# A change to a kernel

A Trainium2 kernel in Tile for eight cores. Each change is traced through the code before it is run; then its result is given, and at the end why.

## The inputs

From the reference program:

~~~python
D_MODEL = 4096
BATCH = 1
SEQ = 256
DEPTH = 1
D_MIX = D_MODEL
D_GLA = D_MIX // 2
D_S5 = D_MIX - D_GLA
GLA_HEADS = 4
GLA_DK_TOTAL = D_GLA // 2
GLA_DK = GLA_DK_TOTAL // GLA_HEADS
GLA_DV = D_GLA // GLA_HEADS
GLA_GATE_RANK = 16
GLA_GATE_TAU = 16.0
GLA_CHUNK = 64
S5_GROUP = 16
S5_GROUPS = D_S5 // S5_GROUP
S5_STATE = 64
S5_DT_MIN = 1e-3
S5_DT_MAX = 1e-1
DEEPNORM_ALPHA = (2.0 * DEPTH) ** 0.25
DEEPNORM_BETA = (8.0 * DEPTH) ** -0.25
NORM_EPS = 1e-5
SPLIT_IDX = (
    GLA_DK_TOTAL,
    2 * GLA_DK_TOTAL,
    2 * GLA_DK_TOTAL + D_GLA,
    2 * GLA_DK_TOTAL + D_GLA + GLA_GATE_RANK,
    2 * GLA_DK_TOTAL + 2 * D_GLA + GLA_GATE_RANK,
    2 * GLA_DK_TOTAL + 2 * D_GLA + GLA_GATE_RANK + D_S5,
)
D_IN = 2 * GLA_DK_TOTAL + 2 * D_GLA + GLA_GATE_RANK + 2 * D_S5
kernel_name = 'hymba_gla_s5_deepnorm_adaln'
_first_inputs = setup_float32
_narrow_inputs = setup_float32
~~~

The reference program's inputs, by name, type and shape, before any split over the cores:

~~~text
x: bfloat16 [1, 256, 4096]
c: bfloat16 [1, 4096]
w_ada: bfloat16 [1, 4096, 12288]
b_ada: bfloat16 [1, 12288]
w_in: bfloat16 [1, 4096, 10256]
w_gla_gate: bfloat16 [1, 16, 1024]
b_gla_gate: bfloat16 [1, 1024]
gla_norm_g: bfloat16 [1, 512]
s5_lambda_re: bfloat16 [1, 128, 64]
s5_lambda_im: bfloat16 [1, 128, 64]
s5_log_dt: bfloat16 [1, 128]
s5_b_re: bfloat16 [1, 128, 64, 16]
s5_b_im: bfloat16 [1, 128, 64, 16]
s5_c_re: bfloat16 [1, 128, 16, 64]
s5_c_im: bfloat16 [1, 128, 16, 64]
s5_d: bfloat16 [1, 2048]
w_glu: bfloat16 [1, 2048, 2048]
b_glu: bfloat16 [1, 2048]
w_out: bfloat16 [1, 4096, 4096]
ln_g: bfloat16 [1, 4096]
ln_b: bfloat16 [1, 4096]
~~~

## The kernel

This version passes the check below.

~~~python
import math
from concourse import mybir
import concourse.bass as bass
from concourse.libnrt import PhysicalAddress, get_dma_mask_from_physical
from concourse.replica_groups import logical_to_physical_core_id
BF = mybir.dt.bfloat16
F32 = mybir.dt.float32
ALU = mybir.AluOpType
ACT = mybir.ActivationFunctionType
ALL8 = ("core_a", "core_b", "hbm")
HEAD = ("core_a", "core_b")
ALPHA = 2.0 ** 0.25
EPS = 1e-5
TWO_PI = 2.0 * math.pi
C1 = 6.28125
C2 = TWO_PI - C1
MAGIC = 12582912.0
DEPTH = 3
def input_shard_spec():
    return {
        "x": (None, None, ALL8),
        "w_out": (None, None, ALL8),
        "w_glu": (None, None, ALL8),
        "b_glu": (None, ALL8),
        "ln_g": (None, ALL8),
        "ln_b": (None, ALL8),
        "s5_lambda_re": (None, ALL8, None),
        "s5_lambda_im": (None, ALL8, None),
        "s5_log_dt": (None, ALL8),
        "s5_b_re": (None, ALL8, None, None),
        "s5_b_im": (None, ALL8, None, None),
        "s5_c_re": (None, ALL8, None, None),
        "s5_c_im": (None, ALL8, None, None),
        "s5_d": (None, ALL8),
        "w_gla_gate": (None, None, HEAD),
        "b_gla_gate": (None, HEAD),
        "gla_norm_g": (None, "hbm"),
    }
def kernel(tc, ins, outs):
    nc = tc.nc
    V, S, G, PE, SP = nc.vector, nc.scalar, nc.gpsimd, nc.tensor, nc.sync
    out = outs[0]
    from contextlib import ExitStack
    ET = mybir.EngineType
    with ExitStack() as es:
        sb = es.enter_context(tc.sbuf_pool(name="sb", bufs=1))
        wp = es.enter_context(tc.sbuf_pool(name="wp", bufs=14))
        ps = es.enter_context(tc.psum_pool(name="ps", bufs=1))
        pscr = es.enter_context(tc.psum_pool(name="pscr", bufs=2))
        def T(shape, dt, name):
            return sb.tile(shape, dt, name=name)
        def bank(tag, dt=F32):
            n = 512 if dt == F32 else 1024
            return ps.tile([128, n], dt, name="pb_" + tag, tag=tag)
        def scr(dt=F32):
            n = 512 if dt == F32 else 1024
            return pscr.tile([128, n], dt, name="scr_" + ("f" if dt == F32 else "b"), tag="scr")
        xT_all = T([128, 8, 1088], BF, "xT_all")
        modA = [T([128, 8, 2], F32, f"modA{j}") for j in range(4)]
        qk2 = T([128, 2, 512], BF, "qk2")
        y_all = T([128, 8, 2, 256], BF, "y_all")
        ss_all = T([128, 8, 2], F32, "ss_all")
        st_all = [T([128, 8, 12], F32, f"st_all{t}") for t in range(2)]
        shared = [xT_all, *modA, qk2, y_all, ss_all, *st_all]
        xTf = xT_all[:]
        og_all = xTf[:, :, 0:512]
        os_all = xTf[:, :, 512:1024]
        og_v = og_all.rearrange("p r (a b) -> p r a b", a=2)
        os_v = os_all.rearrange("p r (a b) -> p r a b", a=2)
        yf = y_all[:].rearrange("p r a b -> p r (a b)")
        fin = [yf, og_all]
        NG = 4 + 10
        cc = es.enter_context(tc.collective(replica_groups=[list(range(8))],
                                            shared_outs=[t[:] for t in shared], sems=NG))
        sems = iter(cc.sems)
        es.enter_context(tc.manual_schedule(engines={ET.PE, ET.DVE, ET.Activation, ET.SP, ET.Pool}))
        def share(dst, src_ap):
            sem = next(sems)
            return sem, cc.remote_dma_broadcast_einops(dst, src_ap, remote_sem=sem, repeat="R p f -> S p R f"), dst
        def arrive(sem, inc, dst):
            cc.wait_inc(sem, inc, acquire=[dst])
        def gather(dst, src_ap, also=()):
            sem = next(sems)
            inc = cc.remote_dma_broadcast_einops(dst, src_ap, remote_sem=sem, repeat="R p f -> S p R f")
            cc.wait_inc(sem, inc, acquire=[dst, *also])
        def send(dst, src, sem, arm, to):
            node = arm.node_id_4
            dp = logical_to_physical_core_id(arm.logical - arm.logical % 8 + to, node)
            mask = get_dma_mask_from_physical(arm.pa.phys, dp)
            pa = PhysicalAddress.from_phys(dp)
            cc.remote_dma(dst, src, remote_sem=sem, pid=pa.pnc, routing_id=arm.pa.rid, dma_engine_mask=mask)
        def incoming(arm, frm):
            node = arm.node_id_4
            sp = logical_to_physical_core_id(arm.logical - arm.logical % 8 + frm, node)
            return get_dma_mask_from_physical(sp, arm.pa.phys).bit_count()
        def send_to_0(dst, src):
            sem = next(sems)
            for arm in tc.SwitchCoreId([ET.Pool], n=512):
                send(dst[:, arm.logical % 8, :], src, sem, arm, 0)
            return sem
        def arrive_at_0(pairs):
            for arm in tc.SwitchCoreId([ET.Pool], n=512):
                if arm.logical % 8 == 0:
                    for sem, dst in pairs:
                        cc.wait_inc(sem, sum(incoming(arm, q) for q in range(8)), acquire=[dst])
        loads = []
        def ld(o, i, depth=DEPTH):
            ld1(o, i, depth)
        def ld1(o, i, depth=DEPTH):
            bi = SP.dma_start(out=o, in_=i)
            if len(loads) >= depth:
                tc.add_manual_dep(bi.ins, loads[-depth].ins.name,
                                  mybir.DependencyInfo(mybir.DependencyClass.Sync, mybir.DependencyReason.DATA),
                                  reason="throttle")
            loads.append(bi)
            return bi
        ones_f = T([128, 128], F32, "ones_f")
        V.memset(ones_f[:], 1.0)
        ident_f = T([128, 128], F32, "ident_f")
        G.affine_select(out=ident_f[:], in_=ones_f[:], pattern=[[-1, 128]], compare_op=ALU.is_equal, fill=0.0,
                        base=0, channel_multiplier=1)
        ident = T([128, 128], BF, "ident")
        V.tensor_copy(ident[:], ident_f[:])
        ones_m = T([128, 128], BF, "ones_m")
        V.memset(ones_m[:], 1.0)
        ones_b = T([128, 1], BF, "ones_b")
        V.memset(ones_b[:], 1.0)
        w_ada, w_in, b_ada = ins["w_ada"], ins["w_in"], ins["b_ada"]
        ada_rows = w_ada[0].rearrange("(p k) n -> p k n", p=128)
        def load_ada(j, q):
            off = (pid // 4) * 4096 + (pid % 4) * 256 + 1024 * j
            t = wp.tile([128, 8, 256], BF, name="w")
            ld(t[:], ada_rows[:, 8 * q:8 * q + 8, bass.ds(off, 256)])
            return t
        def load_win(j, off, n, depth=DEPTH):
            t = wp.tile([128, 8, 256], BF, name="w")
            ld(t[:], w_in[0, 1024 * j:1024 * j + 1024, bass.ds(off, n)].rearrange("(k p) n -> p k n", p=128), depth)
            return t
        xN = T([128, 2, 512], BF, "xN")
        SP.dma_start(out=xN[:], in_=ins["x"][0].rearrange("(t p) d -> p t d", p=128))
        c_t = T([128, 32], BF, "c_t")
        SP.dma_start(out=c_t[:], in_=ins["c"][0].rearrange("(p k) -> p k", p=128))
        def load_glu(q):
            t = wp.tile([128, 8, 256], BF, name="w")
            ld(t[:], ins["w_glu"][0, 1024 * q:1024 * q + 1024, :].rearrange("(k p) n -> p k n", p=128))
            return t
        pid = SP.partition_id()
        OQK = (pid % 2) * 1024 + (pid // 2) * 256
        OV = 2048 + pid * 256
        OZG = 4112 + pid * 256
        OU = 4112 + 2048 + pid * 256
        OZS = 4112 + 4096 + pid * 256
        xTo = T([128, 1088], BF, "xTo")
        warm = T([128, 2], F32, "warm")
        S.activation(warm[:, 0:1], ones_f[:, 0:1], ACT.Tanh)
        prm = T([8, 3, 128], BF, "prm")
        ldt8 = T([8, 2], BF, "ldt8")
        b_t = T([128, 2, 8, 16], BF, "b_t")
        cn = T([128, 2, 2, 64], BF, "cn")
        bad = T([1, 4, 256], BF, "bad")
        ada_w = {0: [load_ada(0, 0)]}
        S.dma_start(out=prm[:, 0, :], in_=ins["s5_lambda_re"][0].rearrange("(j e) p -> j (e p)", e=2))
        S.dma_start(out=prm[:, 1, :], in_=ins["s5_lambda_im"][0].rearrange("(j e) p -> j (e p)", e=2))
        S.dma_start(out=ldt8[:], in_=ins["s5_log_dt"][0].rearrange("(j e) -> j e", e=2))
        ada_w[0].append(load_ada(0, 1))
        SP.dma_start(out=xTo[:, 1024:1088].rearrange("p (a n) -> p a n", a=4),
                     in_=w_in[0, bass.ds(pid * 512, 512), 4096:4112].rearrange("(a p) n -> p a n", p=128))
        S.dma_start(out=cn[:, 0], in_=ins["s5_c_re"][0].rearrange("(f g) h p -> (g h) f p", f=2))
        S.dma_start(out=cn[:, 1], in_=ins["s5_c_im"][0].rearrange("(f g) h p -> (g h) f p", f=2))
        ada_w[0].append(load_ada(0, 2))
        bsrc = b_ada[0].rearrange("(g j r n) -> g j r n", j=4, r=4, n=256)
        SP.dma_start(out=bad[:], in_=bsrc[bass.ds(pid // 4, 1), :, bass.ds(pid % 4, 1), :].rearrange("g j r n -> g j (r n)"))
        ada_w[0].append(load_ada(0, 3))
        win = {0: [load_win(0, OU, 256, 2)]}
        ada_w[1] = [load_ada(1, q) for q in range(2)]
        SP.dma_start(out=b_t[:, 0], in_=ins["s5_b_re"][0].rearrange("(j e) p h -> (e p) j h", e=2))
        SP.dma_start(out=b_t[:, 1], in_=ins["s5_b_im"][0].rearrange("(j e) p h -> (e p) j h", e=2))
        win[0].append(load_win(0, OQK, 256))
        col = T([128, 4, 2], BF, "col")
        for n, nm in enumerate(("s5_d", "b_glu", "b_gla_gate", "gla_norm_g")):
            SP.dma_start(out=col[:, n, :], in_=ins[nm][0].rearrange("(f q) -> q f", f=2))
        ada_w[1] += [load_ada(1, q) for q in range(2, 4)]
        win[0] += [load_win(0, o, 256) for o in (OV, OZG, OZS)]
        nvec = T([128, 32], F32, "nvec")
        G.iota(nvec[:], [[1, 32]], base=0, channel_multiplier=0, allow_small_or_imprecise_dtypes=True)
        s5o = {}
        for nm, shape in (("CA", [128, 2, 8, 9, 32]), ("KT", [128, 2, 8, 128])):
            s5o[nm] = T(shape, BF, nm)
            G.memset(s5o[nm][:], 0.0)
        wgg = T([128, 256], BF, "wgg")
        G.memset(wgg[:], 0.0)
        glT = T([128, 256], BF, "glT")
        G.memset(glT[:], 0.0)
        s5o["W"] = T([128, 2, 2, 8, 128], BF, "W")
        scz = T([128, 32, 32], BF, "scz")
        V.memset(scz[:], 0.0)
        mhalf = T([128, 8], F32, "mhalf")
        V.memset(mhalf[:], -0.5)
        m4 = T([128, 4], F32, "m4")
        V.memset(m4[:], 0.0)
        for j4 in range(4):
            V.memset(m4[32 * j4:32 * j4 + 32, j4:j4 + 1], 1.0)
        seg = T([128, 8, 64], F32, "seg")
        V.memset(seg[:], 1.0)
        V.memset(seg[:, :, 0:1], 0.0)
        def silu_parts(dst, z, tmp):
            S.activation(tmp, z, ACT.Tanh, scale=0.5)
            V.scalar_tensor_tensor(dst, tmp, 1.0, z, ALU.add, ALU.mult)
        ct = T([128, 32], F32, "ct")
        S.activation(ct[:], c_t[:], ACT.Tanh, scale=0.5)
        pt = scr(BF)
        ptv = pt[:].rearrange("p (a b) -> p a b", a=4)
        for i in range(4):
            for t in range(2):
                PE.transpose(ptv[:, i, 128 * t:128 * t + 128], xN[:, t, 128 * i:128 * i + 128], ident[:])
        V.tensor_copy(xTo[:, 0:1024], pt[:])
        sx = share(xTf, xTo[:])
        cf = T([128, 32], F32, "cf")
        V.tensor_scalar(cf[:], c_t[:], 0.5, None, ALU.mult)
        sc = T([128, 32], BF, "sc")
        V.scalar_tensor_tensor(sc[:], ct[:], 1.0, cf[:], ALU.add, ALU.mult)
        V.tensor_copy(scz[:, :, 0:1], sc[:].unsqueeze(2))
        hT = T([128, 32, 256], BF, "hT")
        xTv = [xT_all[:, kt // 4, 256 * (kt % 4):256 * (kt % 4) + 256] for kt in range(32)]
        gw = [xT_all[:, kt // 4, 1024 + 16 * (kt % 4):1040 + 16 * (kt % 4)] for kt in range(32)]
        prep_cm = tc.sbuf_pool(name="prep", bufs=1)
        prep_pool = prep_cm.__enter__()
        prep = s5_prep(tc, nc, T, prep_pool, scr, dict(prm=prm, ldt8=ldt8, b_t=b_t, cn=cn, ident=ident, ident_f=ident_f,
                                                       nvec=nvec, col=col, out=s5o))
        def step(n=1):
            for _ in range(n):
                next(prep, None)
        p_g = bank("b3")
        p_u = bank("b0")
        def warm_pe(n):
            for _ in range(n):
                PE.matmul(p_u[:], ones_m[:], xTo[:, 0:512], start=True, stop=True)
        def mod_out(j, pm):
            for ctile in range(2):
                PE.matmul(pm[:, ctile:ctile + 1], bad[:, j, 128 * ctile:128 * ctile + 128], ones_b[0:1, 0:1],
                          start=False, stop=True, skip_group_check=True)
            ms = T([128, 2], F32, f"ms{j}")
            S.copy(ms[:], pm)
            sm = share(modA[j][:], ms[:])
            if j == 0:
                arrive(*sx)
            arrive(*sm)
        def gemv0():
            pm = p_g[:, 256:258]
            for q in range(4):
                for k in range(8):
                    for ctile in range(2):
                        PE.matmul(pm[:, ctile:ctile + 1], ada_w[0][q][:, k, 128 * ctile:128 * ctile + 128],
                                  sc[:, 8 * q + k:8 * q + k + 1], start=(q == 0 and k == 0 and ctile == 0),
                                  stop=False, skip_group_check=True)
            mod_out(0, pm)
        rows = {}
        def gemv(j, qs):
            if 0 in qs:
                rows[j] = scr()
            for q in qs:
                for k in range(8):
                    i = 32 * (k % 4)
                    PE.matmul(rows[j][i:i + 32, 0:256], scz[:, 8 * q + k, :], ada_w[j][q][:, k, :],
                              start=(q == 0 and k < 4), stop=(q == 3 and k >= 4), skip_group_check=True,
                              tile_position=(0, i))
            if 3 in qs:
                rs = prep_pool.tile([128, 256], F32, name="mrow")
                S.copy(rs[:], rows[j][:, 0:256])
                rows[j] = rs
        def gemv_out(j):
            pm = p_g[:, 256 + 2 * j:258 + 2 * j]
            for ctile in range(2):
                PE.matmul(pm[:, ctile:ctile + 1], rows[j][:, 128 * ctile:128 * ctile + 128], ones_f[:, 0:1],
                          start=False, stop=False, skip_group_check=True)
            mod_out(j, pm)
        def make_h(j):
            s1 = T([128, 8], F32, f"s1_{j}")
            V.tensor_scalar(s1[:], modA[j][:, 4:8, :].rearrange("p r c -> p (r c)"), 1.0, None, ALU.add)
            sh = modA[j][:, 0:4, :].rearrange("p r c -> p (r c)")
            for i in range(8):
                kt = 8 * j + i
                if i % 2 == 1:
                    S.activation(hT[:, kt, :], xTv[kt], ACT.Identity, scale=s1[:, i:i + 1], bias=sh[:, i:i + 1])
                else:
                    V.tensor_scalar(hT[:, kt, :], xTv[kt], s1[:, i:i + 1], sh[:, i:i + 1], ALU.mult, ALU.add)
        p_qk = bank("b1")
        p_v = bank("b2")
        p_zg = bank("b4")
        p_zs = bank("b5")
        def acc_T(pb, w, j, ks=range(8)):
            pv = pb[:].rearrange("p (a b) -> p a b", a=2)
            for k in ks:
                kt = 8 * j + k
                for f in range(2):
                    PE.matmul(pv[:, f, :], w[:, k, 128 * f:128 * f + 128], hT[:, kt, :],
                              start=(kt == 0 and f == 0), stop=(kt == 31), skip_group_check=True)
        def acc_v(w, j, ks=range(8)):
            for k in ks:
                kt = 8 * j + k
                for t in range(2):
                    PE.matmul(p_v[:, 256 * t:256 * t + 256], hT[:, kt, 128 * t:128 * t + 128], w[:, k, :],
                              start=(kt == 0 and t == 0), stop=(kt == 31), skip_group_check=True)
        def acc_g(j):
            for kt in range(8 * j, 8 * j + 8):
                i = 32 * (kt % 4)
                PE.matmul(p_g[i:i + 16, 0:256], gw[kt], hT[:, kt, :], start=False, stop=(kt >= 28),
                          skip_group_check=True, tile_position=(0, i))
        step(2)
        gemv0()
        warm_pe(16)
        step(3)
        warm_pe(8)
        make_h(0)
        step(1)
        for i in range(4):
            SP.dma_start(out=wgg[32 * i:32 * i + 16, :], in_=ins["w_gla_gate"][0])
        win[1] = [load_win(1, OU, 256)]
        ada_w[2] = [load_ada(2, q) for q in range(2)]
        win[1].append(load_win(1, OQK, 256))
        ada_w[2] += [load_ada(2, q) for q in range(2, 4)]
        win[1] += [load_win(1, o, 256) for o in (OV, OZG, OZS)]
        badg = T([1, 512], BF, "badg")
        SP.dma_start(out=badg[:], in_=b_ada[0:1, bass.ds(pid * 512 + 8192, 512)])
        win[2] = [load_win(2, OU, 256)]
        ada_w[3] = [load_ada(3, q) for q in range(2)]
        win[2].append(load_win(2, OQK, 256))
        ada_w[3] += [load_ada(3, q) for q in range(2, 4)]
        win[2] += [load_win(2, o, 256) for o in (OV, OZG, OZS)]
        lnr = T([1, 2, 512], BF, "lnr")
        SP.dma_start(out=lnr[:, 0, :], in_=ins["ln_g"][0:1, :])
        SP.dma_start(out=lnr[:, 1, :], in_=ins["ln_b"][0:1, :])
        ones_r = T([1, 128], BF, "ones_r")
        V.memset(ones_r[:], 1.0)
        win[3] = [load_win(3, o, 256) for o in (OU, OQK, OV, OZG, OZS)]
        for j in range(3):
            wu, wqk, wv, wzg, wzs = win[j]
            acc_T(p_u, wu, j)
            acc_g(j)
            step()
            gemv(j + 1, range(0, 2))
            acc_T(p_qk, wqk, j)
            gemv(j + 1, range(2, 4))
            step()
            acc_v(wv, j, range(0, 4))
            gemv_out(j + 1)
            acc_v(wv, j, range(4, 8))
            step()
            make_h(j + 1)
            acc_T(p_zg, wzg, j)
            step()
            acc_T(p_zs, wzs, j)
        step(20)
        mask = T([128, 128], F32, "mask")
        G.affine_select(out=mask[:], in_=ones_f[:], pattern=[[1, 128]], compare_op=ALU.is_ge, fill=0.0,
                        base=0, channel_multiplier=-1)
        V.memset(mask[0:64, 64:128], 0.0)
        prep_cm.__exit__(None, None, None)
        s5 = s5o
        wo = []
        def load_wo(q):
            t = wp.tile([128, 8, 256], BF, name="w")
            tv = t[:].rearrange("p a b -> p (a b)").rearrange("p (a b) -> p a b", a=4)
            src = ins["w_out"][0, 512 * q:512 * q + 512, :].rearrange("(k p) n -> p k n", p=128)
            ld(tv, src)
            wo.append(tv)
        def load_gate(q):
            t = wp.tile([128, 8, 256], BF, name="w")
            tv = t[:].rearrange("p a b -> p (a b)").rearrange("p (a b) -> p a b", a=4)
            ld(tv, ada_rows[:, 4 * q:4 * q + 4, bass.ds(pid * 512 + 8192, 512)])
            return tv
        wgt = [load_gate(q) for q in range(4)]
        wgl = [load_glu(q) for q in range(2)]
        wgt += [load_gate(q) for q in range(4, 8)]
        for q in range(8):
            load_wo(q)
        late = es.enter_context(tc.sbuf_pool(name="late", bufs=1))
        rot = es.enter_context(tc.sbuf_pool(name="rot", bufs=8))
        def T(shape, dt, name):
            return late.tile(shape, dt, name=name)
        def X(name, shape=(128, 512)):
            return rot.tile(list(shape), F32, name=name, tag="x")
        wu, wqk, wv, wzg, wzs = win[3]
        acc_g(3)
        for i in range(4):
            S.copy(glT[32 * i:32 * i + 16, :], p_g[32 * i:32 * i + 16, 0:256])
        S.activation(warm[:, 0:1], mhalf[:, 0:1], ACT.Softplus)
        nbg = T([128, 2], F32, "nbg")
        V.tensor_scalar(nbg[:], s5["colf"][:, 2, :], -1.0, None, ALU.mult)
        acc_T(p_u, wu, 3)
        uT = T([128, 2, 256], BF, "uT")
        uTf = uT[:].rearrange("p a b -> p (a b)")
        V.tensor_copy(uTf, p_u[:])
        uz = T([128, 4, 512], BF, "uz")
        for j4 in range(4):
            V.tensor_scalar(uz[:, j4, :], uTf, m4[:, j4:j4 + 1], None, ALU.mult)
        pl = scr()
        for d in range(2):
            PE.matmul(pl[:, 256 * d:256 * d + 256], wgg[:, 128 * d:128 * d + 128], glT[:], start=(d == 0), stop=True,
                      skip_group_check=True)
        la = X("la")
        for d in range(2):
            S.activation(la[:, 256 * d:256 * d + 256], pl[:, 256 * d:256 * d + 256], ACT.Softplus, scale=-1.0,
                         bias=nbg[:, d:d + 1])
        acc_T(p_qk, wqk, 3)
        qks = T([128, 512], BF, "qks")
        V.tensor_copy(qks[:], p_qk[:])
        qsem = next(sems)
        for arm in tc.SwitchCoreId([ET.Pool], n=512):
            rank = arm.logical % 8
            for to in (rank, rank ^ 1):
                send(qk2[:, rank % 2, :], qks[:], qsem, arm, to)
            cc.wait_inc(qsem, incoming(arm, rank) + incoming(arm, rank ^ 1), acquire=[qk2[:]])
        bc = X("bc", [128, 8, 64])
        bcf = bc[:].rearrange("p a b -> p (a b)")
        V.tensor_tensor_scan(bcf, seg[:].rearrange("p a b -> p (a b)"), la[:], 0.0, ALU.mult, ALU.add)
        bd = X("bd", [128, 8, 64])
        V.tensor_tensor(bd[:], bc[:, :, 63:64].to_broadcast([128, 8, 64]), bc[:], ALU.subtract)
        eb = T([128, 512], F32, "eb")
        ei = T([128, 512], F32, "ei")
        ee = T([128, 512], F32, "ee")
        el = T([128, 8], F32, "el")
        S.activation(ei[:], bcf, ACT.Exp, scale=1.0 / 16)
        S.activation(eb[:], bcf, ACT.Exp, scale=-1.0 / 16)
        S.activation(ee[:], bd[:].rearrange("p a b -> p (a b)"), ACT.Exp, scale=-1.0 / 16)
        S.activation(el[:], bc[:, :, 63], ACT.Exp, scale=-1.0 / 16)
        P = bank("b0")
        Pv = P[:].rearrange("p (r j c) -> p r j c", r=2, j=8)
        first = True
        uzv = uz[:].rearrange("p j (f c s) -> p j f c s", f=2, s=8)
        for ft in range(2):
            for r in range(2):
                for s in range(8):
                    PE.matmul(Pv[:, r, 4 * ft:4 * ft + 4, :], s5["W"][:, ft, r, 7 - s, :], uzv[:, :, ft, :, s], start=first,
                              stop=(s == 7), skip_group_check=True)
                    first = False
        acc_v(wv, 3)
        vN = T([128, 2, 256], BF, "vN")
        S.copy(vN[:].rearrange("p a b -> p (a b)"), p_v[:])
        S.activation(warm[:, 1:2], el[:, 0:1], ACT.Gelu_apprx_tanh)
        Y = bank("b1")
        Yv = Y[:].rearrange("p (f c i) -> p f c i", f=2, c=32)
        uv = uT[:].rearrange("p f (c i) -> p f c i", i=8)
        first = True
        for ft in range(2):
            for tau in range(8):
                PE.matmul(Yv[:, ft, :, tau:8], s5["KT"][:, ft, tau, :], uv[:, ft, :, 0:8 - tau], start=first,
                          stop=False, skip_group_check=True)
                first = False
        cosb = s5["cosc"][:].unsqueeze(1).to_broadcast([128, 2, 256])
        Pf = P[:].rearrange("p (r n) -> p r n", r=2)
        t1 = X("s5t1", [128, 2, 256])
        t2 = X("s5t2", [128, 2, 256])
        sinc = s5["sinc"]
        V.tensor_tensor(t1[:], Pf, cosb, ALU.mult)
        V.tensor_tensor(t2[:, 0, :], Pf[:, 1, :], sinc[:], ALU.mult)
        V.tensor_tensor(t2[:, 1, :], Pf[:, 0, :], sinc[:], ALU.mult)
        V.tensor_tensor(t1[:, 0, :], t1[:, 0, :], t2[:, 0, :], ALU.add)
        V.tensor_tensor(t1[:, 1, :], t1[:, 1, :], t2[:, 1, :], ALU.subtract)
        R = X("s5R", [128, 2, 256])
        V.tensor_tensor_scan(R[:].rearrange("p r n -> p (r n)"), s5["dec"][:].rearrange("p r n -> p (r n)"),
                             t1[:].rearrange("p r n -> p (r n)"), 0.0, ALU.mult, ALU.add)
        t3 = X("s5t3", [128, 2, 256])
        V.tensor_tensor(t3[:], R[:], cosb, ALU.mult)
        V.tensor_tensor(t2[:, 0, :], R[:, 1, :], sinc[:], ALU.mult)
        V.tensor_tensor(t2[:, 1, :], R[:, 0, :], sinc[:], ALU.mult)
        St = T([128, 2, 8, 32], BF, "s5S")
        Sf = St[:].rearrange("p r j c -> p r (j c)")
        V.tensor_tensor(Sf[:, 0, :], t3[:, 0, :], t2[:, 0, :], ALU.subtract)
        V.tensor_tensor(Sf[:, 1, :], t3[:, 1, :], t2[:, 1, :], ALU.add)
        acc_T(p_zg, wzg, 3)
        for i in range(8):
            for j in range(8):
                ft, j4 = j // 4, j % 4
                for r in range(2):
                    PE.matmul(Yv[32 * j4:32 * j4 + 32, ft, 1:32, i], s5["CA"][:, r, j, i + 1, :], St[:, r, j, 0:31],
                              start=False, stop=(i == 7 and r == 1), skip_group_check=True,
                              tile_position=(0, 32 * j4))
        yT = T([128, 512], BF, "yT")
        S.activation(yT[:], Y[:], ACT.Gelu_apprx_tanh)
        gather(yf, yT[:], also=[og_all])
        pgt = bank("b3")
        def gate(qs):
            for q in qs:
                for k in range(4):
                    PE.matmul(pgt[32 * k:32 * k + 32, :], scz[:, 4 * q + k, :], wgt[q][:, k, :], start=(q == 0),
                              stop=(q == 7), skip_group_check=True, tile_position=(0, 32 * k))
        qd = T([128, 512], BF, "qd")
        ki = T([128, 512], BF, "ki")
        ke = T([128, 512], BF, "ke")
        V.tensor_tensor(ke[:], qk2[:, 1, :], ee[:], ALU.mult)
        V.tensor_tensor(ki[:], qk2[:, 1, :], ei[:], ALU.mult)
        V.scalar_tensor_tensor(qd[:], qk2[:, 0, :], 1.0 / 16, eb[:], ALU.mult, ALU.mult)
        pk = scr(BF)
        for t in range(2):
            for d in range(2):
                PE.transpose(pk[:, 256 * t + 128 * d:256 * t + 128 * d + 128], ke[:, 256 * d + 128 * t:256 * d + 128 * t + 128],
                             ident[:])
        keN = T([128, 2, 256], BF, "keN")
        S.copy(keN[:].rearrange("p a b -> p (a b)"), pk[:, 0:512])
        pa = scr()
        for t in range(2):
            for d in range(2):
                o = 256 * d + 128 * t
                PE.matmul(pa[:, 128 * t:128 * t + 128], ki[:, o:o + 128], qd[:, o:o + 128],
                          start=(t == 0 and d == 0), stop=(d == 1), skip_group_check=True)
        at = T([128, 2, 128], BF, "at")
        V.tensor_tensor(at[:], pa[:, 0:256].rearrange("p (t i) -> p t i", t=2),
                        mask[:].unsqueeze(1).to_broadcast([128, 2, 128]), ALU.mult)
        acc_T(p_zs, wzs, 3, range(0, 4))
        tz = X("tz")
        zg = T([128, 512], F32, "zg")
        Sf32, Sb = [], []
        po = None
        for c in range(3):
            r0 = 64 * (c % 2)
            pU = scr()
            for d in range(2):
                PE.matmul(pU[:, 256 * d:256 * d + 256], keN[r0:r0 + 64, c // 2, 128 * d:128 * d + 128],
                          vN[r0:r0 + 64, c // 2, :], start=(d == 0), stop=True, skip_group_check=True)
            sf = T([128, 2, 256], F32, f"Sf{c}")
            sbb = T([128, 2, 256], BF, f"Sb{c}")
            if c == 0:
                V.tensor_copy(sf[:].rearrange("p a b -> p (a b)"), pU[:])
            else:
                for d in range(2):
                    V.scalar_tensor_tensor(sf[:, d, :], Sf32[-1][:, d, :], el[:, 4 * d + c:4 * d + c + 1],
                                           pU[:, 256 * d:256 * d + 256], ALU.mult, ALU.add)
            V.tensor_copy(sbb[:].rearrange("p a b -> p (a b)"), sf[:].rearrange("p a b -> p (a b)"))
            Sf32.append(sf)
            Sb.append(sbb)
            if c == 0:
                po = bank("b2")
                first = True
                for e in range(2):
                    for t in range(2):
                        PE.matmul(po[:, 256 * e + 128 * t:256 * e + 128 * t + 128], vN[:, t, 128 * e:128 * e + 128], at[:, t, :],
                                  start=first, stop=False, skip_group_check=True)
                        first = False
                S.activation(tz[:], p_zg[:], ACT.Tanh, scale=0.5)
                acc_T(p_zs, wzs, 3, range(4, 8))
            else:
                for e in range(2):
                    for d in range(2):
                        PE.matmul(po[:, 256 * e + 64 * c:256 * e + 64 * c + 64], Sb[c - 1][:, d, 128 * e:128 * e + 128],
                                  qd[:, 256 * d + 64 * c:256 * d + 64 * c + 64], start=False, stop=(d == 1),
                                  skip_group_check=True)
                gate([0, 1] if c == 1 else [2])
        V.scalar_tensor_tensor(zg[:], tz[:], 1.0, p_zg[:], ALU.add, ALU.mult)
        c = 3
        for e in range(2):
            for d in range(2):
                PE.matmul(po[:, 256 * e + 64 * c:256 * e + 64 * c + 64], Sb[c - 1][:, d, 128 * e:128 * e + 128],
                          qd[:, 256 * d + 64 * c:256 * d + 64 * c + 64], start=False, stop=(d == 1),
                          skip_group_check=True)
        osq = T([128, 512], BF, "osq")
        S.activation(osq[:], po[:], ACT.Square)
        gate([3])
        pss = scr()
        first = True
        for t in range(2):
            for e in range(2):
                PE.matmul(pss[:, t:t + 1], osq[:, 256 * e + 128 * t:256 * e + 128 * t + 128], ones_b[:, 0:1],
                          start=first, stop=(e == 1), skip_group_check=True)
                first = False
        ssl = T([128, 2], F32, "ssl")
        V.tensor_copy(ssl[:], pss[:, 0:2])
        gather(ss_all[:], ssl[:])
        gnh = T([128, 2], F32, "gnh")
        V.tensor_scalar(gnh[:], s5["colf"][:, 3, :], 0.5, None, ALU.mult)
        ogb = T([128, 2, 256], BF, "ogb")
        for e in range(2):
            V.scalar_tensor_tensor(ogb[:, e, :], zg[:, 256 * e:256 * e + 256], gnh[:, e:e + 1],
                                   po[:, 256 * e:256 * e + 256], ALU.mult, ALU.mult)
        gather(og_all, ogb[:].rearrange("p e t -> p (e t)"))
        zs = T([128, 512], F32, "zs")
        tz2 = X("tz2")
        silu_parts(zs[:], p_zs[:], tz2[:])
        pgl = bank("b0")
        def glu(kts):
            for kt in kts:
                for f in range(2):
                    PE.matmul(pgl[:, 256 * f:256 * f + 256], wgl[kt // 8][:, kt % 8, 128 * f:128 * f + 128],
                              y_all[:, kt // 2, kt % 2, :], start=(kt == 0 and f == 0), stop=(kt == 15),
                              skip_group_check=True)
        glu(range(0, 8))
        gate([4])
        glu(range(8, 16))
        bgh = T([128, 2], F32, "bgh")
        V.tensor_scalar(bgh[:], s5["colf"][:, 1, :], 0.5, None, ALU.mult)
        gt = X("gt")
        for f in range(2):
            S.activation(gt[:, 256 * f:256 * f + 256], pgl[:, 256 * f:256 * f + 256], ACT.Tanh, scale=0.5,
                         bias=bgh[:, f:f + 1])
        V.scalar_tensor_tensor(gt[:], gt[:], 1.0, yT[:], ALU.add, ALU.mult)
        osb = T([128, 512], BF, "osb")
        V.scalar_tensor_tensor(osb[:], gt[:], 0.25, zs[:], ALU.mult, ALU.mult)
        gather(os_all, osb[:])
        rs = T([128, 4, 2], F32, "rs")
        ssp = ss_all[:].rearrange("p (h b) t -> p h b t", b=2)
        V.tensor_tensor(rs[:], ssp[:, :, 0, :], ssp[:, :, 1, :], ALU.add)
        V.tensor_scalar(rs[:], rs[:], 1.0 / 512, EPS, ALU.mult, ALU.add)
        G.tensor_tensor(rs[:].rearrange("p h t -> p (h t)"), rs[:].rearrange("p h t -> p (h t)"), mhalf[:], ALU.pow)
        gate([5])
        pln = scr()
        PE.matmul(pln[:], ones_r[:], lnr[:, 0, :], start=True, stop=True)
        lng = T([128, 512], BF, "lng")
        S.copy(lng[:], pln[:])
        lngn = X("lngn")
        S.mul(lngn[:], pln[:], -1.0)
        pln2 = scr()
        PE.matmul(pln2[:], ones_r[:], lnr[:, 1, :], start=True, stop=True)
        lnb = T([128, 512], BF, "lnb")
        S.copy(lnb[:], pln2[:])
        gate([6, 7])
        gr = T([128, 512], BF, "gr")
        S.copy(gr[:], pgt[:])
        def proj(pm, kt, t, start, stop, lo=None):
            src = og_v if kt < 16 else os_v
            k2 = kt % 16
            n, lo = (512, 0) if lo is None else (256, lo)
            PE.matmul(pm[:, 0:n], src[:, k2 // 2, k2 % 2, 128 * t:128 * t + 128], wo[kt // 4][:, kt % 4, lo:lo + n],
                      start=start, stop=stop, skip_group_check=True)
        acc = [T([128, 512], F32, f"acc{t}") for t in range(2)]
        heads = (("b1", "b4"), ("b2", "b0"))
        for h in range(4):
            for t in range(2):
                ph = bank(heads[h % 2][t])
                for kt in range(4 * h, 4 * h + 4):
                    proj(ph, kt, t, kt == 4 * h, kt == 4 * h + 3)
                if h == 0:
                    V.tensor_scalar(acc[t][:], ph[:], rs[:, h, t:t + 1], None, ALU.mult)
                else:
                    V.scalar_tensor_tensor(acc[t][:], ph[:], rs[:, h, t:t + 1], acc[t][:], ALU.mult, ALU.add)
            if h == 0:
                pgb = scr()
                PE.matmul(pgb[:], ones_m[:], gr[:], start=True, stop=False)
                PE.matmul(pgb[:], ones_r[:], badg[:], start=False, stop=True)
                gb = T([128, 512], F32, "gb")
                S.copy(gb[:], pgb[:])
        pm = [[bank("b3"), bank("b5")], [bank("b1"), bank("b4")]]
        ax = [X("ax0"), X("ax1")]
        for t in range(2):
            S.mul(ax[t][:], xN[:, t, :], ALPHA)
        V.tensor_tensor(acc[0][:], acc[0][:], gb[:], ALU.mult)
        V.tensor_tensor(acc[0][:], acc[0][:], ax[0][:], ALU.add)
        G.tensor_tensor(acc[1][:], acc[1][:], gb[:], ALU.mult)
        G.tensor_tensor(acc[1][:], acc[1][:], ax[1][:], ALU.add)
        r = [X("r0"), X("r1")]
        rg = [X("rg0"), X("rg1")]
        st = [T([128, 12], F32, f"st{t}") for t in range(2)]
        mv = T([128, 2, 2], F32, "mv")
        rstd = T([128, 2], F32, "rstd")
        yo = T([128, 2, 512], BF, "yo")
        def resid(t, h):
            c = slice(256 * h, 256 * h + 256)
            V.tensor_tensor(r[t][:, c], pm[t][h][:, 0:256], gb[:, c], ALU.mult)
            V.tensor_tensor(r[t][:, c], r[t][:, c], acc[t][:, c], ALU.add)
            V.bn_stats(st[t][:, 6 * h:6 * h + 6], r[t][:, c])
        def aggr(t):
            V.bn_aggr(mv[:, t, :], st_all[t][:].rearrange("p r s -> p (r s)"))
            V.tensor_scalar(rstd[:, t:t + 1], mv[:, t, 1:2], EPS, None, ALU.add)
            G.tensor_tensor(rstd[:, t:t + 1], rstd[:, t:t + 1], mhalf[:, 0:1], ALU.pow)
        def normed(t):
            V.scalar_tensor_tensor(rg[t][:], lngn[:], mv[:, t, 0:1], rg[t][:], ALU.mult, ALU.add)
            V.scalar_tensor_tensor(yo[:, t, :], rg[t][:], rstd[:, t:t + 1], lnb[:], ALU.mult, ALU.add)
            return send_to_0(fin[t], yo[:, t, :])
        def mix(t, q, hs=range(2)):
            for h in hs:
                for kt in range(4 * q, 4 * q + 4):
                    proj(pm[t][h], kt, t, kt == 16, kt == 31, 256 * h)
        mix(0, 4)
        mix(0, 5)
        mix(1, 4)
        mix(0, 6)
        mix(0, 7)
        c = [slice(256 * h, 256 * h + 256) for h in range(2)]
        V.tensor_tensor(r[0][:, c[0]], pm[0][0][:, 0:256], gb[:, c[0]], ALU.mult)
        V.tensor_tensor(r[0][:, c[0]], r[0][:, c[0]], acc[0][:, c[0]], ALU.add)
        V.tensor_tensor(r[0][:, c[1]], pm[0][1][:, 0:256], gb[:, c[1]], ALU.mult)
        V.bn_stats(st[0][:, 0:6], r[0][:, c[0]])
        V.tensor_tensor(r[0][:, c[1]], r[0][:, c[1]], acc[0][:, c[1]], ALU.add)
        V.bn_stats(st[0][:, 6:12], r[0][:, c[1]])
        s0 = share(st_all[0][:], st[0][:])
        G.tensor_tensor(rg[0][:], r[0][:], lng[:], ALU.mult)
        for h in range(2):
            for q in (5, 6, 7):
                mix(1, q, [h])
            resid(1, h)
        arrive(*s0)
        s1 = share(st_all[1][:], st[1][:])
        aggr(0)
        f0 = normed(0)
        V.tensor_tensor(rg[1][:], r[1][:], lng[:], ALU.mult)
        arrive(*s1)
        aggr(1)
        arrive_at_0([(f0, fin[0])])
        f1 = normed(1)
        arrive_at_0([(f1, fin[1])])
        with tc.If(pid < 1):
            for t in range(2):
                SP.dma_start(out=out[0, 128 * t:128 * t + 128, :].rearrange("p (r n) -> p r n", r=8), in_=fin[t])
def s5_prep(tc, nc, T_out, prep, scr, a):
    def T(shape, dt, name):
        return prep.tile(shape, dt, name=name)
    V, S, G, PE = nc.vector, nc.scalar, nc.gpsimd, nc.tensor
    ident, ident_f, nvec, o = a["ident"], a["ident_f"], a["nvec"], a["out"]
    prm, ldt8, b_t, cn = a["prm"], a["ldt8"], a["b_t"], a["cn"]
    BAs = [prep.tile([128, 8, 4, 2, 16], BF, name=f"BA{i}") for i in range(4)]
    for t in BAs:
        G.memset(t[:], 0.0)
    V.tensor_copy(prm[:, 2, :].rearrange("p (e q) -> p e q", e=2), ldt8[:].unsqueeze(2).to_broadcast([8, 2, 64]))
    pp = scr(BF)
    for n in range(3):
        PE.transpose(pp[:, 8 * n:8 * n + 8], prm[:, n, :], ident[0:8, 0:8])
    pr = T([128, 3, 8], F32, "pr")
    V.tensor_copy(pr[:].rearrange("p a b -> p (a b)"), pp[:, 0:24])
    lr, li = pr[:, 0, :], pr[:, 1, :]
    dt = T([128, 8], F32, "dt")
    S.activation(dt[:], pr[:, 2, :], ACT.Exp)
    zr = T([128, 8], F32, "zr")
    zi = T([128, 8], F32, "zi")
    V.tensor_tensor(zr[:], lr, dt[:], ALU.mult)
    V.tensor_tensor(zi[:], li, dt[:], ALU.mult)
    def reduce_angle(dst, x, k, shift):
        if shift:
            V.tensor_scalar(dst, x, shift, None, ALU.add)
            x = dst
        V.tensor_scalar(k, x, 1.0 / TWO_PI, MAGIC, ALU.mult, ALU.add)
        V.tensor_scalar(k, k, MAGIC, None, ALU.subtract)
        V.scalar_tensor_tensor(dst, k, -C1, x, ALU.mult, ALU.add)
        V.scalar_tensor_tensor(dst, k, -C2, dst, ALU.mult, ALU.add)
        V.tensor_scalar(dst, dst, 3.1415925, -3.1415925, ALU.min, ALU.max)
    yield
    k8 = T([128, 8], F32, "k8")
    r1 = T([128, 8], F32, "r1")
    reduce_angle(r1[:], zi[:], k8[:], 0.0)
    ph = T([128, 8], F32, "ph")
    V.tensor_scalar(ph[:], r1[:], 8.0, None, ALU.mult)
    reduce_angle(ph[:], ph[:], k8[:], 0.0)
    N1 = 72
    ang = T([128, N1 + 256], F32, "ang")
    nb = nvec[:, 0:9].unsqueeze(1).to_broadcast([128, 8, 9])
    cb = nvec[:, 0:32].unsqueeze(1).to_broadcast([128, 8, 32])
    V.tensor_tensor(ang[:, 0:N1].rearrange("p (j n) -> p j n", j=8), r1[:].unsqueeze(2).to_broadcast([128, 8, 9]), nb, ALU.mult)
    V.tensor_tensor(ang[:, N1:N1 + 256].rearrange("p (j n) -> p j n", j=8), ph[:].unsqueeze(2).to_broadcast([128, 8, 32]),
                    cb, ALU.mult)
    kk = T([128, N1 + 256], F32, "kk")
    sn = T_out([128, N1 + 256], F32, "sn")
    cs = T_out([128, N1 + 256], F32, "cs")
    reduce_angle(sn[:], ang[:], kk[:], 0.0)
    yield
    reduce_angle(cs[:], ang[:], kk[:], math.pi / 2)
    mg = T([128, 8, 9], F32, "mg")
    V.tensor_tensor(mg[:], zr[:].unsqueeze(2).to_broadcast([128, 8, 9]), nb, ALU.mult)
    S.activation(mg[:], mg[:], ACT.Exp)
    yield
    S.activation(sn[:], sn[:], ACT.Sin)
    S.activation(cs[:], cs[:], ACT.Sin)
    o["cosc"], o["sinc"] = _View(cs[:, N1:N1 + 256]), _View(sn[:, N1:N1 + 256])
    al = T([128, 8, 9], F32, "al")
    be = T([128, 8, 9], F32, "be")
    V.tensor_tensor(al[:], mg[:], cs[:, 0:N1].rearrange("p (j n) -> p j n", j=8), ALU.mult)
    V.tensor_tensor(be[:], mg[:], sn[:, 0:N1].rearrange("p (j n) -> p j n", j=8), ALU.mult)
    dec = T_out([128, 2, 8, 32], F32, "dec")
    V.tensor_copy(dec[:].rearrange("p r j c -> p r j c"),
                  mg[:, :, 8:9].unsqueeze(1).to_broadcast([128, 2, 8, 32]))
    V.memset(dec[:].rearrange("p r j c -> p (r j) c")[:, :, 0:1], 0.0)
    o["dec"] = _View(dec[:].rearrange("p r j c -> p r (j c)"))
    cd = T([128, 4, 2, 64], BF, "cd")
    V.tensor_copy(cd[:], cn[:].rearrange("p a b c -> p (a b) c").unsqueeze(2).to_broadcast([128, 4, 2, 64]))
    yield
    pc = scr(BF)
    for n in range(4):
        PE.transpose(pc[:, 128 * n:128 * n + 128], cd[:, n].rearrange("p a b -> p (a b)"), ident[:])
    Cc = T([128, 16, 16], F32, "Cc")
    pcv = pc[:, 0:512].rearrange("p (n e h) -> p n e h", n=16, e=2)
    for e in range(2):
        V.tensor_copy(Cc[64 * e:64 * e + 64], pcv[64 * e:64 * e + 64, :, e, :])
    Cn = T([128, 16, 16], F32, "Cn")
    V.tensor_scalar(Cn[:], Cc[:], -1.0, None, ALU.mult)
    nr = T([128, 8], F32, "nr")
    V.tensor_scalar(nr[:], al[:, :, 1], 1.0, None, ALU.subtract)
    ni = be[:, :, 1]
    den = T([128, 8], F32, "den")
    tA = T([128, 8], F32, "tA")
    V.tensor_tensor(den[:], lr, lr, ALU.mult)
    V.tensor_tensor(tA[:], li, li, ALU.mult)
    V.tensor_tensor(den[:], den[:], tA[:], ALU.add)
    V.reciprocal(den[:], den[:])
    f = T([128, 2, 8], F32, "f")
    V.tensor_tensor(f[:, 0, :], nr[:], lr, ALU.mult)
    V.tensor_tensor(tA[:], ni, li, ALU.mult)
    V.tensor_tensor(f[:, 0, :], f[:, 0, :], tA[:], ALU.add)
    V.tensor_tensor(f[:, 0, :], f[:, 0, :], den[:], ALU.mult)
    V.tensor_tensor(f[:, 1, :], ni, lr, ALU.mult)
    V.tensor_tensor(tA[:], nr[:], li, ALU.mult)
    V.tensor_tensor(f[:, 1, :], f[:, 1, :], tA[:], ALU.subtract)
    V.tensor_tensor(f[:, 1, :], f[:, 1, :], den[:], ALU.mult)
    yield
    colf = T_out([128, 4, 2], F32, "colf")
    V.tensor_copy(colf[:], a["col"][:])
    o["colf"] = colf
    frb = f[:, 0, :].unsqueeze(2).to_broadcast([128, 8, 16])
    fib = f[:, 1, :].unsqueeze(2).to_broadcast([128, 8, 16])
    bb = T([128, 2, 8, 16], F32, "bb")
    tB = T([128, 8, 16], F32, "tB")
    V.tensor_tensor(bb[:, 0], b_t[:, 0], frb, ALU.mult)
    V.tensor_tensor(tB[:], b_t[:, 1], fib, ALU.mult)
    V.tensor_tensor(bb[:, 0], bb[:, 0], tB[:], ALU.subtract)
    V.tensor_tensor(bb[:, 1], b_t[:, 1], frb, ALU.mult)
    V.tensor_tensor(tB[:], b_t[:, 0], fib, ALU.mult)
    V.tensor_tensor(bb[:, 1], bb[:, 1], tB[:], ALU.add)
    B2b = T([128, 16, 2, 16], BF, "B2b")
    V.memset(B2b[:], 0.0)
    bbv = bb[:].rearrange("p r j h -> p (r j) h")
    for e in range(2):
        V.tensor_copy(B2b[64 * e:64 * e + 64, :, e, :], bbv[64 * e:64 * e + 64])
    B2f = B2b[:].rearrange("p n e h -> p n (e h)")
    CA, KT, W = o["CA"], o["KT"], o["W"]
    sh8 = [128, 4, 8, 16]
    pend = None
    for ft in range(2):
        js = slice(4 * ft, 4 * ft + 4)
        ab = al[:, js, 0:8].unsqueeze(3).to_broadcast(sh8)
        bb_ = be[:, js, 0:8].unsqueeze(3).to_broadcast(sh8)
        bre = bb[:, 0, js, :].unsqueeze(2).to_broadcast(sh8)
        bim = bb[:, 1, js, :].unsqueeze(2).to_broadcast(sh8)
        for r, (x, y, op) in enumerate(((bre, bim, ALU.subtract), (bim, bre, ALU.add))):
            yield
            u1 = prep.tile(sh8, F32, name="u1")
            u2 = prep.tile(sh8, F32, name="u2")
            V.tensor_tensor(u1[:], x, ab, ALU.mult)
            V.tensor_tensor(u2[:], y, bb_, ALU.mult)
            BA = BAs[2 * ft + r]
            for e in range(2):
                q = slice(64 * e, 64 * e + 64)
                V.tensor_tensor(BA[q, :, :, e, :].rearrange("p n j h -> p j n h"), u1[q], u2[q], op)
            if pend is not None:
                pend()
            def pend(ft=ft, r=r, BA=BA):
                pw = scr(BF)
                for n in range(8):
                    PE.transpose(pw[:, 128 * n:128 * n + 128], BA[:, n].rearrange("p j e h -> p (j e h)"), ident[:])
                S.copy(W[:, ft, r].rearrange("p n q -> p (n q)"), pw[:])
    sh9 = [128, 4, 9, 16]
    for ft in range(2):
        js = slice(4 * ft, 4 * ft + 4)
        ab = al[:, js, :].unsqueeze(3).to_broadcast(sh9)
        bb_ = be[:, js, :].unsqueeze(3).to_broadcast(sh9)
        cre, cnre = Cc[:, 4 * ft:4 * ft + 4, :], Cn[:, 4 * ft:4 * ft + 4, :]
        cnim = Cn[:, 8 + 4 * ft:8 + 4 * ft + 4, :]
        for r, (x, y) in enumerate(((cre, cnim), (cnim, cnre))):
            yield
            u1 = prep.tile(sh9, F32, name="v1")
            u2 = prep.tile(sh9, F32, name="v2")
            V.tensor_tensor(u1[:], x.unsqueeze(2).to_broadcast(sh9), ab, ALU.mult)
            V.tensor_tensor(u2[:], y.unsqueeze(2).to_broadcast(sh9), bb_, ALU.mult)
            for e in range(2):
                q = slice(64 * e, 64 * e + 64)
                V.tensor_tensor(CA[q, r, js, :, 16 * e:16 * e + 16], u1[q], u2[q], ALU.add)
            if pend is not None:
                pend()
                pend = None
    yield
    pk = scr()
    for j in range(8):
        ft, j4 = j // 4, j % 4
        for r in range(2):
            PE.matmul(pk[32 * j4:32 * j4 + 32, 256 * ft:256 * ft + 256], B2f[:, 8 * r + j, :],
                      CA[:, r, j, 0:8, :].rearrange("p n h -> p (n h)"), start=(ft == 0 and r == 0), stop=(r == 1),
                      skip_group_check=True, tile_position=(0, 32 * j4))
    for j4 in range(4):
        S.copy(KT[32 * j4:32 * j4 + 32, :, :, 32 * j4:32 * j4 + 32],
               pk[32 * j4:32 * j4 + 32, :].rearrange("p (f t h) -> p f t h", f=2, t=8))
    for ft in range(2):
        V.scalar_tensor_tensor(KT[:, ft, 0, :], ident_f[:], colf[:, 0, ft:ft + 1], KT[:, ft, 0, :], ALU.mult, ALU.add)
class _View:
    def __init__(self, ap):
        self.ap = ap
    def __getitem__(self, key):
        if key == slice(None):
            return self.ap
        return self.ap[key]
~~~

## The check

Each version is built for the chip and then run in the instruction-level simulator with its race detector on. The run must end, and the outputs must be finite and agree with the reference within bounds. A version can fail by a data race, a semaphore race, a deadlock, NaN or inf, wrong values, a read of memory that it has not written, or a refusal by the build. The simulator fills memory that was never written with NaN and refuses most reads of bytes that still belong to an earlier tile. Tile gives a tile its slot at its first write; tiles of one tag take their slots in the order in which the code first writes them, while other ready work may be reordered; a deadlock over slots is found when the kernel is built. The race detector takes semaphore waits and drains, with what follows from them, as order. Queue order serves between TensorE's matmuls and transposes, except in the row-tile case below; on another engine it does not order a compute instruction's write after an earlier compute instruction's read, whatever the distance. It also counts as data races, when nothing orders them, two engines on one PSUM bank and 32-partition quadrant, reads included; two matmuls from different row tiles of one tiling mode into one bank and quadrant; and two Pool instructions in which different Q7 cores both read or both write the same 16 partitions, the cores being counted from each operand's start partition. A wait on an engine's compute instruction covers its earlier compute instructions. Most reads of SBUF or PSUM bytes last written under another tensor's name are refused, padding included.

## Change 1, to the kernel above

~~~diff
--- before.py
+++ after.py
@@ -59,17 +59,18 @@
         modA = [T([128, 8, 2], F32, f"modA{j}") for j in range(4)]
         qk2 = T([128, 2, 512], BF, "qk2")
         y_all = T([128, 8, 2, 256], BF, "y_all")
-        ss_all = T([128, 8, 2], F32, "ss_all")
         st_all = [T([128, 8, 12], F32, f"st_all{t}") for t in range(2)]
-        shared = [xT_all, *modA, qk2, y_all, ss_all, *st_all]
+        shared = [xT_all, *modA, qk2, y_all, *st_all]
         xTf = xT_all[:]
         og_all = xTf[:, :, 0:512]
-        os_all = xTf[:, :, 512:1024]
+        os_all = xTf[:, :, 544:1056]
+        ogs_all = xTf[:, :, 0:516]
+        ss_all = xTf[:, :, 512:516]
         og_v = og_all.rearrange("p r (a b) -> p r a b", a=2)
         os_v = os_all.rearrange("p r (a b) -> p r a b", a=2)
         yf = y_all[:].rearrange("p r a b -> p r (a b)")
         fin = [yf, og_all]
-        NG = 4 + 10
+        NG = 4 + 9
         cc = es.enter_context(tc.collective(replica_groups=[list(range(8))],
                                             shared_outs=[t[:] for t in shared], sems=NG))
         sems = iter(cc.sems)
@@ -478,7 +479,7 @@
                               tile_position=(0, 32 * j4))
         yT = T([128, 512], BF, "yT")
         S.activation(yT[:], Y[:], ACT.Gelu_apprx_tanh)
-        gather(yf, yT[:], also=[og_all])
+        gather(yf, yT[:], also=[ogs_all])
         pgt = bank("b3")
         def gate(qs):
             for q in qs:
@@ -504,12 +505,16 @@
                 o = 256 * d + 128 * t
                 PE.matmul(pa[:, 128 * t:128 * t + 128], ki[:, o:o + 128], qd[:, o:o + 128],
                           start=(t == 0 and d == 0), stop=(d == 1), skip_group_check=True)
+        tz = X("tz")
+        S.activation(tz[:], p_zg[:], ACT.Tanh, scale=0.5)
+        gnh = T([128, 2], F32, "gnh")
+        V.tensor_scalar(gnh[:], s5["colf"][:, 3, :], 0.5, None, ALU.mult)
         at = T([128, 2, 128], BF, "at")
         V.tensor_tensor(at[:], pa[:, 0:256].rearrange("p (t i) -> p t i", t=2),
                         mask[:].unsqueeze(1).to_broadcast([128, 2, 128]), ALU.mult)
+        zg = T([128, 512], F32, "zg")
+        V.scalar_tensor_tensor(zg[:], tz[:], 1.0, p_zg[:], ALU.add, ALU.mult)
         acc_T(p_zs, wzs, 3, range(0, 4))
-        tz = X("tz")
-        zg = T([128, 512], F32, "zg")
         Sf32, Sb = [], []
         po = None
         for c in range(3):
@@ -537,7 +542,6 @@
                         PE.matmul(po[:, 256 * e + 128 * t:256 * e + 128 * t + 128], vN[:, t, 128 * e:128 * e + 128], at[:, t, :],
                                   start=first, stop=False, skip_group_check=True)
                         first = False
-                S.activation(tz[:], p_zg[:], ACT.Tanh, scale=0.5)
                 acc_T(p_zs, wzs, 3, range(4, 8))
             else:
                 for e in range(2):
@@ -546,15 +550,18 @@
                                   qd[:, 256 * d + 64 * c:256 * d + 64 * c + 64], start=False, stop=(d == 1),
                                   skip_group_check=True)
                 gate([0, 1] if c == 1 else [2])
-        V.scalar_tensor_tensor(zg[:], tz[:], 1.0, p_zg[:], ALU.add, ALU.mult)
         c = 3
         for e in range(2):
             for d in range(2):
                 PE.matmul(po[:, 256 * e + 64 * c:256 * e + 64 * c + 64], Sb[c - 1][:, d, 128 * e:128 * e + 128],
                           qd[:, 256 * d + 64 * c:256 * d + 64 * c + 64], start=False, stop=(d == 1),
                           skip_group_check=True)
+        ogb = T([128, 516], BF, "ogb")
         osq = T([128, 512], BF, "osq")
         S.activation(osq[:], po[:], ACT.Square)
+        for e in range(2):
+            V.scalar_tensor_tensor(ogb[:, 256 * e:256 * e + 256], zg[:, 256 * e:256 * e + 256], gnh[:, e:e + 1],
+                                   po[:, 256 * e:256 * e + 256], ALU.mult, ALU.mult)
         gate([3])
         pss = scr()
         first = True
@@ -563,16 +570,9 @@
                 PE.matmul(pss[:, t:t + 1], osq[:, 256 * e + 128 * t:256 * e + 128 * t + 128], ones_b[:, 0:1],
                           start=first, stop=(e == 1), skip_group_check=True)
                 first = False
-        ssl = T([128, 2], F32, "ssl")
-        V.tensor_copy(ssl[:], pss[:, 0:2])
-        gather(ss_all[:], ssl[:])
-        gnh = T([128, 2], F32, "gnh")
-        V.tensor_scalar(gnh[:], s5["colf"][:, 3, :], 0.5, None, ALU.mult)
-        ogb = T([128, 2, 256], BF, "ogb")
-        for e in range(2):
-            V.scalar_tensor_tensor(ogb[:, e, :], zg[:, 256 * e:256 * e + 256], gnh[:, e:e + 1],
-                                   po[:, 256 * e:256 * e + 256], ALU.mult, ALU.mult)
-        gather(og_all, ogb[:].rearrange("p e t -> p (e t)"))
+        V.tensor_copy(ogb[:, 512:514], pss[:, 0:2])
+        V.tensor_tensor(ogb[:, 514:516], pss[:, 0:2], ogb[:, 512:514], ALU.subtract)
+        gather(ogs_all, ogb[:])
         zs = T([128, 512], F32, "zs")
         tz2 = X("tz2")
         silu_parts(zs[:], p_zs[:], tz2[:])
@@ -597,8 +597,11 @@
         V.scalar_tensor_tensor(osb[:], gt[:], 0.25, zs[:], ALU.mult, ALU.mult)
         gather(os_all, osb[:])
         rs = T([128, 4, 2], F32, "rs")
-        ssp = ss_all[:].rearrange("p (h b) t -> p h b t", b=2)
-        V.tensor_tensor(rs[:], ssp[:, :, 0, :], ssp[:, :, 1, :], ALU.add)
+        ssp = ss_all.rearrange("p r (a t) -> p r a t", a=2)
+        sr = T([128, 8, 2], F32, "sr")
+        V.tensor_tensor(sr[:], ssp[:, :, 0, :], ssp[:, :, 1, :], ALU.add)
+        srp = sr[:].rearrange("p (h b) t -> p h b t", b=2)
+        V.tensor_tensor(rs[:], srp[:, :, 0, :], srp[:, :, 1, :], ALU.add)
         V.tensor_scalar(rs[:], rs[:], 1.0 / 512, EPS, ALU.mult, ALU.add)
         G.tensor_tensor(rs[:].rearrange("p h t -> p (h t)"), rs[:].rearrange("p h t -> p (h t)"), mhalf[:], ALU.pow)
         gate([5])
~~~

### Trace

1. The diff, hunk by hunk.
 - `ss_all` stops being its own F32 tile and becomes `xTf[:, :, 512:516]` (BF). `os_all` moves from 512:1024 to 544:1056. `ogs_all` is 0:516. `NG` goes from 14 to 13, and `shared` loses one tile.
 - The y gather acquires `ogs_all` in place of `og_all`.
 - `tz`, `gnh` and `zg` are computed before the state loop, `tz` and `zg` reading `p_zg` (bank b4).
 - The tanh inside the loop and the old `zg` line go.
 - `ogb` becomes [128, 516] and is filled directly after `Square`, from `po` (bank b2).
 - `ssl` and two gathers are replaced by two writes into `ogb[:, 512:516]` and one gather.
 - `rs` is formed through a new `sr`.

2. Semaphore count. `next(sems)` runs for sx (1), modA j=0..3 (4), `qsem` (1), y (1), ogs (1), os (1), s0 and s1 (2), f0 and f1 (2). That is 13, equal to `4 + 9`. The removed gather took one semaphore with it, and each remaining one has a single purpose. No wait can be met by another transfer's increment.

3. Layout inside a rank's row of `xT_all`, 1088 elements. og has 0:512, hi sums 512:514, lo sums 514:516, a gap 516:544, os 544:1056, and the rest runs to 1088. The ranges are disjoint and in bounds. os starts at byte 1088, aligned for bf16. `os_v` splits 512 as (2, 256), so `proj` reads `src[:, k2 // 2, k2 % 2, ...]` within 544:1056. The gap is read by nothing after `make_h`.

4. Does the moved `os_all` overwrite live data? Columns 1024:1056 hold the gate weights `gw[kt]` for kt%4 = 0 and 1, which the old os region did not touch. Their last reader is `acc_g(3)` on the TensorEngine, placed before `acc_T(p_u, wu, 3)`. A remote core could write os here while these reads run.
 The chain: `acc_g(3)` precedes the P and Y matmuls on the same engine; `S.activation(yT[:], Y[:], ...)` waits for Y. The Trainium skill's TensorEngine page states that matmuls start and complete in program order, and the check says a wait covers earlier instructions. So this core's y send follows those reads. A sender of os has an `osb` that comes from `gt`, from `pgl`, from `y_all`, which needs all eight y arrivals; its Pool queue has also passed the y wait. The write is therefore after the reads on every core, including loopback. The same chain covers columns 544:1024: the `hT` tiles from `make_h(3)` are all consumed by `acc_T(p_u, wu, 3)`. This closes.

5. Is the wider ogs write safe at 512:516? These columns belong to kt%4 = 2 and are read only by `make_h`. `also=[ogs_all]` makes the y wait take these bytes locally, and the ogs send stands behind that wait on Pool. From another core, the write follows that core's y wait, hence this core's y send and all its `make_h` reads. The removed ss gather gave no ordering that og relied on: its wait came after the y wait on the same queue.

6. Shapes of the gather. Source `ogb[:]` is [128, 516], destination [128, 8, 516], pattern `"R p f -> S p R f"`. Row length is 1032 bytes with a 2176-byte step. Both sides are BF, so no cast. The increment comes from the call itself, so `wait_inc` matches whatever size is sent. Sizes from 8 bytes (`ms`) to 2176 bytes already go through the same call.

7. Who writes `ogb` before the send? e=0 writes 0:256, e=1 writes 256:512; `tensor_copy` writes 512:514; the subtract writes 514:516. All 516 columns are written. The subtract reads `ogb[:, 512:514]` just written by the same engine; that read-after-write is within one tile and Tile sets its wait. It has one PSUM operand (`pss`) and one SBUF operand, legal by the skill's PSUM page. Output goes to SBUF in bf16, as the existing `Sf` subtract does.

8. Values. hi = bf16(s), lo = bf16(s − hi), so hi + lo keeps roughly 16 significant bits, ample before `EPS` and the power. On reading, `"p r (a t) -> p r a t"` with a=2 gives a=0 as hi for t=0,1 and a=1 as lo. `sr[p, r, t]` is F32 [128, 8, 2]; `(h b)` with b=2 pairs ranks 0+1, 2+3, 4+5, 6+7, as the old `ssp` did. The formula is unchanged.

9. Bank b2, a new pairing: `S.activation(osq[:], po[:], ACT.Square)` and the two vector reads of `po` now stand next to each other with no data dependency. Earlier, the vector reads came after `ssl`, which came from `pss` and so from `osq`. Does anything order the two engines, since two reads count as a conflict? Tile's bank tracker serializes any same-bank pair of two engines within a tensor, reads included, and both accesses are to the one tile `po`. The wait is emitted by Tile, so vector reads follow the Square. Of all the changes, this one leans most on a mechanism rather than on data flow.

10. Bank b4. The tanh reads `p_zg` after `acc_T(p_zg, wzg, 3)`, which stands before the Y state matmuls. `zg` needs `tz`, so its read follows the tanh. `acc_T(p_zs, ...)` is in b5, a different bank. b4 is retaken only by `heads`, after `zg`.

11. Tag "x", eight slots. First writes: la, bc, bd, s5t1, s5t2, s5R, s5t3, tz. tz is still the eighth and takes an empty slot; tz2 is ninth and reuses la's, as before. `tz` is not overtaken by another tile of the tag.

12. In-order queues. ScalarE: keN, then tz, then the `Square`; tz needs only finished matmuls. VectorE: gnh, at, zg, then loop copies; zg needs tz. The TensorEngine needs `at` for po at c=0, and `at` needs `pa`, issued earlier. No cycle. `gnh` is ready before `ogb`. Pool: y wait, ogs send and wait, os send and wait, then the power op; `rs` on VectorE needs the ogs wait, which depends only on sends made earlier on every core.

13. `fin[1]` is still `og_all`, 512 columns. Core 0's og reads in the head loop precede its `st[1]` share, and every f1 sender has waited for that. `sr` reads of 512:516 are outside fin.

14. Space: `ss_all` (64 bytes) and `ssl` leave; `sr` (64) and 8 more bytes of `ogb` come. Growth is negligible.

15. Forecast: no fault was met. The riskiest new access is the pair of reads of `po`, closed by Tile's same-bank serialization; next is os over `gw`, closed by the y exchange behind `acc_g(3)`. The change should pass.

Verdict before the run: it passes the check (chance of passing: 85 in 100).

### Result

The version passed the check.

## Why change 1 passed

A near version produced NaN or inf:

~~~text
concourse.bass_interp.WorkerFailure: Worker process crashed during simulation: 2 (exit code 1), 3 (exit code 1), 4 (exit code 1), 7 (exit code 1)
Worker 2 raised bass_rust.NonfiniteError: ogb_3024 has 1 nan elements, 0.0015140503875968993%
(The other workers' errors are in this exception's `raised`, and on stderr.)
~~~

From that version to this one:

~~~diff
--- before.py
+++ after.py
@@ -66,5 +66,5 @@
         os_all = xTf[:, :, 544:1056]
         ogs_all = xTf[:, :, 0:516]
-        ss_all = xTf[:, :, 512:516].bitcast(F32)
+        ss_all = xTf[:, :, 512:516]
         og_v = og_all.rearrange("p r (a b) -> p r a b", a=2)
         os_v = os_all.rearrange("p r (a b) -> p r a b", a=2)
@@ -571,5 +571,6 @@
                           start=first, stop=(e == 1), skip_group_check=True)
                 first = False
-        V.tensor_copy(ogb[:, 512:516].bitcast(F32), pss[:, 0:2])
+        V.tensor_copy(ogb[:, 512:514], pss[:, 0:2])
+        V.tensor_tensor(ogb[:, 514:516], pss[:, 0:2], ogb[:, 512:514], ALU.subtract)
         gather(ogs_all, ogb[:])
         zs = T([128, 512], F32, "zs")
@@ -597,6 +598,9 @@
         gather(os_all, osb[:])
         rs = T([128, 4, 2], F32, "rs")
-        ssp = ss_all.rearrange("p (h b) t -> p h b t", b=2)
-        V.tensor_tensor(rs[:], ssp[:, :, 0, :], ssp[:, :, 1, :], ALU.add)
+        ssp = ss_all.rearrange("p r (a t) -> p r a t", a=2)
+        sr = T([128, 8, 2], F32, "sr")
+        V.tensor_tensor(sr[:], ssp[:, :, 0, :], ssp[:, :, 1, :], ALU.add)
+        srp = sr[:].rearrange("p (h b) t -> p h b t", b=2)
+        V.tensor_tensor(rs[:], srp[:, :, 0, :], srp[:, :, 1, :], ALU.add)
         V.tensor_scalar(rs[:], rs[:], 1.0 / 512, EPS, ALU.mult, ALU.add)
         G.tensor_tensor(rs[:].rearrange("p h t -> p (h t)"), rs[:].rearrange("p h t -> p (h t)"), mhalf[:], ALU.pow)
~~~

The sums of squares now travel in the BF tile that carries the GLA output, which is where this change could most easily have broken. `V.tensor_copy(ogb[:, 512:514], pss[:, 0:2])` and the subtract into `ogb[:, 514:516]` store each sum as two bf16 numbers, so every element of `ogb` is finite when read as its own dtype. `sr` adds hi and lo back in F32.

The near version stored F32 through `.bitcast(F32)`. The message reports 1 nan in `ogb`: 128 × 516 = 66048 elements, and 1/66048 is the printed 0.001514%. The message names neither the element nor the instruction, but columns 0:512 are written alike in the version that passed and the sums are finite there, so it is the low half of one finite F32 read as a bf16 NaN. The check tests each operand in the dtype of the view through which it is read, and `gather(ogs_all, ogb[:])` reads `ogb` without a bitcast, so as bf16. Whether a chip would move those bits unharmed is not run.

Placement holds through `gather(yf, yT[:], also=[ogs_all])`. The `wait_inc` in `gather` holds no engine, but this core's later accesses to acquired buffers wait for the count, and the ogs broadcast writes `ogs_all`. It therefore follows all eight y sends, each behind that core's `make_h` reads. The widened range covers 512:516. os waits through `osb`, which needs `y_all`.

The trace in hindsight. Step 8 decided it: a hi and a lo bf16 value, added in F32. It did not name the danger of raw F32 bits in a BF tile.

Step 4, "its Pool queue has also passed the y wait", step 5, "stands behind that wait on Pool" and "its wait came after the y wait on the same queue", and step 12, "Pool: y wait, ogs send and wait", take the waits to be made on Pool at the `wait_inc` calls, which is false: these `wait_inc` calls execute nothing on Pool. The ogs send waits because it writes the acquired `ogs_all`. Step 4's other chain, through `y_all`, stands.

Step 10, "retaken only by `heads`", is false: `pm` takes `bank("b4")` too, also after `zg`.

The pass settles, for the simulator, the paired reads of `po` in step 9 and os over `gw` in step 4.

To carry over. When an F32 value is packed into a bf16 tile to share one transfer, check that each element is finite in the dtype of every view through which it is read, here the bf16 of the transfer, and that the acquire list covers the widened destination.
